# A change to a kernel

A Trainium2 kernel in Tile for eight cores. Each change is traced through the code before it is run; then its result is given, and at the end why.

## The inputs

From the reference program:

~~~python
D_MODEL = 1024
BATCH = 1
SEQ = 256
DEPTH = 2
N_HEADS = 16
HEAD_DIM = D_MODEL // N_HEADS
D_FF = 4 * D_MODEL
N_MIXERS = 2
N_A_LAYERS = (DEPTH + 1) // 2
N_B_LAYERS = DEPTH // 2
NUM_BUCKETS = 32
MAX_DISTANCE = 128
MOBA_BLOCK = 256
MOBA_TOPK = 3
MOBA_Q_CHUNK = 64
DSA_Q_LORA = 256
DSA_KV_LORA = 256
IDX_HEADS = 8
IDX_DIM = 64
DSA_TOPK_MAX = 256
DSA_Q_CHUNK = 128
DSA_IN_DIM = DSA_Q_LORA + DSA_KV_LORA + IDX_DIM + IDX_HEADS
EPS = 1e-6
NEG = -1e30
kernel_name = "hybrid_moba_dsa_decoder"
_drawn_inputs = setup_float32
def setup_float32(seed: int = 0) -> dict:
    key = jax.random.key(0)
    ks = jax.random.split(key, 20)
    D, H, Dh = D_MODEL, N_HEADS, HEAD_DIM
    nrm = lambda k, shape, s: jax.random.normal(k, shape, jnp.float32) * s
    gain = lambda k, shape: 1.0 + 0.05 * jax.random.normal(k, shape, jnp.float32)
    return {
        "x": nrm(ks[0], (BATCH, SEQ, D), 1.0),
        "rel_bias": nrm(ks[1], (NUM_BUCKETS, H), 0.2),
        "ln_attn": gain(ks[2], (DEPTH, D)),
        "ln_mlp": gain(ks[3], (DEPTH, D)),
        "moba_w_qkv": nrm(ks[4], (N_A_LAYERS, D, 3 * D), D ** -0.5),
        "moba_w_o": nrm(ks[5], (N_A_LAYERS, D, D), D ** -0.5),
        "dsa_w_in": nrm(ks[6], (N_B_LAYERS, D, DSA_IN_DIM), D ** -0.5),
        "dsa_g_q": gain(ks[7], (N_B_LAYERS, DSA_Q_LORA)),
        "dsa_g_kv": gain(ks[8], (N_B_LAYERS, DSA_KV_LORA)),
        "dsa_w_uq": nrm(ks[9], (N_B_LAYERS, DSA_Q_LORA, H * Dh), DSA_Q_LORA ** -0.5),
        "dsa_w_qi": nrm(ks[10], (N_B_LAYERS, DSA_Q_LORA, IDX_HEADS * IDX_DIM), DSA_Q_LORA ** -0.5),
        "dsa_w_uk": nrm(ks[11], (N_B_LAYERS, H, Dh, DSA_KV_LORA), DSA_KV_LORA ** -0.5),
        "dsa_w_uv": nrm(ks[12], (N_B_LAYERS, H, DSA_KV_LORA, Dh), DSA_KV_LORA ** -0.5),
        "dsa_w_o": nrm(ks[13], (N_B_LAYERS, H * Dh, D), (H * Dh) ** -0.5),
        "mlp_w_up": nrm(ks[14], (DEPTH, D, D_FF), D ** -0.5),
        "mlp_w_down": nrm(ks[15], (DEPTH, D_FF, D), 0.5 * D_FF ** -0.5),
        "final_norm": gain(ks[16], (D,)),
    }
def setup_float32(seed=0):
    import zlib
    import numpy as np
    out = dict(_drawn_inputs(seed))
    spreads = {}
    factors = {'dsa_g_kv': 3.604}
    for name, (base, spread) in spreads.items():
        noise = np.random.default_rng([zlib.crc32(name.encode()), seed]).standard_normal(out[name].shape)
        drawn = base * np.exp(spread * noise) if base else spread * noise
        out[name] = __import__('jax').numpy.asarray(drawn.astype(out[name].dtype))
    for name, factor in factors.items():
        out[name] = (out[name] * factor).astype(out[name].dtype)
    return out
def setup_inputs():
    return {k: jnp.asarray(v).astype(jnp.bfloat16) for k, v in setup_float32(0).items()}
~~~

## The kernel

This version passes the check below. Parts that the changes do not touch are left out, as marked.

~~~python
import math
import ml_dtypes
import numpy as np
import concourse.bass as bass
from concourse import mybir
BF = mybir.dt.bfloat16
F32 = mybir.dt.float32
A = mybir.AluOpType
AF = mybir.ActivationFunctionType
AX = mybir.AxisListType.X
ALL8 = ("core_a", "core_b", "hbm")
G = [list(range(8))]
NEG = -1e30
EPS = 1e-6
def input_shard_spec():
    return {
        "moba_w_o": (None, None, ALL8),
        "mlp_w_up": (None, None, ALL8),
        "mlp_w_down": (None, ALL8, None),
    }
def _consts():
    eye = np.eye(128, dtype=np.float32)
    j128 = eye[::-1]
    j1 = np.zeros((128, 128), np.float32)
    for half in range(2):
# ... lines 26 to 29 left out
    rep[:32] = np.tile(np.eye(32, dtype=np.float32), (1, 4))
# ... lines 31 to 50 left out
def kernel(tc, ins, outs):
    nc = tc.nc
    E = mybir.EngineType
    with tc.manual_schedule(engines={E.PE, E.Activation, E.DVE}):
        _kernel(tc, nc, ins, outs[0])
def _kernel(tc, nc, ins, out):
# ... lines 57 to 62 left out
    tdram = nc.dram_tensor("bias_scratch", [16, 512], BF)
    tdram2 = nc.dram_tensor("bias_own", [2, 384], BF)
    mm = nc.tensor.matmul
    V, S, PL = nc.vector, nc.scalar, nc.gpsimd
    H2 = range(2)
    with tc.sbuf_pool(name="sb", bufs=1) as pool, tc.sbuf_pool(name="wk", bufs=2) as wk, \
            tc.psum_pool(name="ps", bufs=7) as pp:
        def ps(shape=(128, 512), dt=F32):
            return pp.tile(list(shape), dt, name="ps", tag="ps")
        def T(shape, dt, name, tag=None):
            return pool.tile(list(shape), dt, name=name, tag=tag or name)
        def W(shape, dt, name, bufs=2):
            return wk.tile(list(shape), dt, name=name, tag=name, bufs=bufs)
        def after(load, gate):
            tc.add_manual_dep(
                load.ins, gate.ins.name,
                mybir.DependencyInfo(mybir.DependencyClass.Sync, mybir.DependencyReason.DATA), reason="load order")
        def sync_load(o, i, gate=None):
            d_ = nc.sync.dma_start(out=o, in_=i)
            if gate is not None:
                after(d_, gate)
        zb = T([128, 512], BF, "zb")
        V.memset(zb[:], 0.0)
        pdum = pp.tile([128, 512], F32, name="pdum", tag="pdum", bufs=1)
        def keep_warm(n):
            for _ in range(n):
                mm(pdum[:], zb[:, 0:128], zb[:], start=True, stop=True)
        warm = T([128, 2], F32, "warm")
        V.memset(warm[:], 0.0)
        S.activation(warm[:, 1:2], warm[:, 0:1], AF.Exp)
        xt = [T([128, 1024], BF, f"xt{t}") for t in H2]
        sync_load(xt[0][:], x[0, 0:128, :])
        eyes = T([128, 256], BF, "eyes")
        sync_load(eyes[:], eyes_d[:])
        ident, j128 = eyes[:, 0:128], eyes[:, 128:256]
        rb = T([33, 16], BF, "rb")
        V.memset(rb[32:33], 1.0)
        nc.scalar.dma_start(out=rb[0:32], in_=ins["rel_bias"][:, :])
        oh = T([33, 512], BF, "oh")
        nc.scalar.dma_start(out=oh[:], in_=oh_d[:])
        gl = T([42, 128], BF, "gl")
        nc.scalar.dma_start(out=gl[0:16], in_=ins["ln_attn"][:, :].rearrange("l (k p) -> (l k) p", p=128))
        sync_load(xt[1][:], x[0, 128:256, :])
        pid = nc.sync.partition_id()
        pidv = nc.vector.partition_id()
        wqkv = [T([128, 8, 128], BF, f"wqkv{b}") for b in range(3)]
        def load_qkv(b, gate=None):
            sync_load(wqkv[b][:], ins["moba_w_qkv"][0][:, bass.ds(pid * 128 + b * 1024, 128)]
                      .rearrange("(k p) c -> p k c", p=128), gate)
        onesf = T([128, 128], F32, "onesf")
        V.memset(onesf[:], 1.0)
        mhalf = T([128, 2], F32, "mhalf")
        V.memset(mhalf[:], -0.5)
        epst = T([128, 1], F32, "epst")
        V.memset(epst[:], EPS)
        identf = T([128, 128], F32, "identf")
        V.tensor_copy(identf[:], ident)
        def rsqrt(dst, src):
            n, w = src.shape
            PL.tensor_tensor(dst, src, mhalf[0:n, 0:w], op=A.pow)
        rs = T([128, 2], F32, "rs")
        ss = T([128, 4], F32, "ss")
        pgl, ptb = ps([128, 42], BF), ps([2, 384])
        xp = [[ps([128, 8 // n, 128], BF) for _ in range(n)] for n in (4, 2)]
        gT = T([128, 42], F32, "gT")
        def transpose_x(t):
            for k in range(8):
                nc.tensor.transpose(xp[t][k % len(xp[t])][:, k // len(xp[t])], xt[t][:, k * 128:(k + 1) * 128], ident)
        def square_x(t):
            junk = W([128, 1024], BF, "junk", 1)
            S.activation(junk[:], xt[t][:], AF.Square, accum_out=ss[:, t:t + 1])
        def mean_x(t):
            V.tensor_scalar(ss[:, 2 + t:3 + t], ss[:, t:t + 1], 1.0 / 1024, EPS, op0=A.mult, op1=A.add)
            rsqrt(rs[:, t:t + 1], ss[:, 2 + t:3 + t])
        xT = [[(T([128, 128], BF, f"xh{t}{k}"), T([128, 128], BF, f"xl{t}{k}")) for k in range(8)] for t in H2]
        def split_hi(t, k):
            S.activation(xT[t][k][0][:], xp[t][k % len(xp[t])][:, k // len(xp[t])], AF.Copy, scale=gT[:, k:k + 1])
        def split_lo(t, k):
            V.scalar_tensor_tensor(xT[t][k][1][:], xp[t][k % len(xp[t])][:, k // len(xp[t])], gT[:, k:k + 1], xT[t][k][0][:],
                                   op0=A.mult, op1=A.subtract)
        QT, KT, Vv = [None] * 2, [None] * 2, [None] * 2
        rbc, rd = [None] * 2, [None] * 2
        def row_scale_v(t):
            rd[t] = W([128, 128], F32, "rd")
            V.tensor_scalar(rd[t][:], identf[:], rs[:, t:t + 1], None, op0=A.mult)
        prow = [None] * 2
        def row_scale_mm(t):
            mm(prow[t][:], onesf[:], rd[t][:], start=True, stop=True)
        def row_scale_copy(t):
            rbc[t] = T([128, 128], F32, f"rbc{t}")
            S.copy(rbc[t][:], prow[t][:])
        def project(b, t):
            p = ps([128, 128])
            for k in range(8):
                for e in H2:
                    if b < 2:
                        mm(p[:], wqkv[b][:, k], xT[t][k][e][:], start=k + e == 0, stop=k + e == 8)
                    else:
                        mm(p[:], xT[t][k][e][:], wqkv[2][:, k], start=k + e == 0, stop=k + e == 8)
            return p
        def finish(b, t, p):
            v = T([128, 128], F32, f"qkv{b}{t}")
            if b == 0:
                V.scalar_tensor_tensor(v[:], p[:], 0.125, rbc[t][:], op0=A.mult, op1=A.mult)
                QT[t] = v
            elif b == 1:
                V.tensor_tensor(v[:], p[:], rbc[t][:], op=A.mult)
                KT[t] = v
            else:
                S.activation(v[:], p[:], AF.Copy, scale=rs[:, t:t + 1])
                Vv[t] = v
# ... lines 174 to 190 left out
        def sm_max(t, h, pS):
            nk = 128 * (t + 1)
            V.reduce_max(nms[t][:, h:h + 1], pS[h][:, :nk], axis=AX, negate=True)
        def sm_exp(t, h, pS):
            nk = 128 * (t + 1)
            S.activation(Ps[t][h][:, :nk], pS[h][:, :nk], AF.Exp, bias=nms[t][:, h:h + 1],
                         accum_out=nms[t][:, 2 + h:3 + h])
        def sm_norm(t, h):
            nk = 128 * (t + 1)
            V.reciprocal(nms[t][:, 4 + h:5 + h], nms[t][:, 2 + h:3 + h])
            V.tensor_scalar(Ps[t][h][:, :nk], Ps[t][h][:, :nk], nms[t][:, 4 + h:5 + h], None, op0=A.mult)
        def transpose_p(t):
            for h in H2:
                p = ps([128, 2, 128])
                for kt in range(t + 1):
                    nc.tensor.transpose(p[:, kt], Ps[t][h][:, kt * 128:(kt + 1) * 128], identf[:])
                if h:
                    S.copy(PTs[t][:, h, :t + 1], p[:, :t + 1])
                else:
                    V.tensor_copy(PTs[t][:, h, :t + 1], p[:, :t + 1])
        oTa = []
        def attend(t):
            po = ps([128, 128])
            for h in H2:
                hs = slice(h * 64, h * 64 + 64)
                for kt in range(t + 1):
                    mm(po[hs], Vv[kt][:, hs], PTs[t][:, h, kt], start=kt == 0, stop=kt == t)
            oT = T([128, 2, 128], BF, f"oT{t}")
            S.copy(oT[:, 0], po[:])
            V.tensor_tensor(oT[:, 1], po[:], oT[:, 0], op=A.subtract)
            oa = T([128, 8, 2, 128], BF, f"oTa{t}")
            with tc.collective(replica_groups=G, shared_outs=[oa[:]], sems=1, stream=f"half{t}") as cc:
                inc = cc.remote_dma_broadcast_einops(oa[:], oT[:], remote_sem=cc.sems[0],
                                                     repeat="R p e f -> S p R e f")
                cc.wait_inc(cc.sems[0], inc, acquire=[oa[:]])
            oTa.append(oa)
        keep_warm(3)
        square_x(0)
        transpose_x(0)
        load_qkv(0)
        load_qkv(1)
        rb2 = T([33, 2], BF, "rb2")
        V.tensor_copy(rb2[:], rb[:, bass.ds(pidv * 2, 2)])
        mm(ptb[:], rb2[:], oh[:, 0:384], start=True, stop=True)
        nc.tensor.transpose(pgl[:, 0:16], gl[0:16], ident[0:16, 0:16])
        mean_x(0)
        V.tensor_copy(gT[:, 0:16], pgl[:, 0:16])
        tb2 = T([2, 384], BF, "tb2")
        tcopy = V.tensor_copy(tb2[:], ptb[:])
        nc.sync.dma_start(out=tdram2[:, :], in_=tb2[:])
        transpose_x(1)
        load_qkv(2, tcopy)
        for h in H2:
            s_ = tdram2[h:h + 1, 0:256].copy()
            s_ = bass.AP(tensor=s_.tensor, offset=s_.offset, ap=[[1, 128], [1, 256]])
            nc.sync.dma_start(out=strip[:, h], in_=s_)
        xo = T([128, 2, 128], BF, "xo")
        sync_load(xo[:], x[0][:, bass.ds(pid * 128, 128)].rearrange("(t p) c -> p t c", p=128), tcopy)
        wo1 = T([128, 8, 128], BF, "wo1")
        sync_load(wo1[:], ins["moba_w_o"][0].rearrange("(k p) c -> p k c", p=128), tcopy)
        sync_load(gl[16:32], ins["ln_mlp"][:, :].rearrange("l (k p) -> (l k) p", p=128), tcopy)
        sync_load(gl[32:40], ins["final_norm"][:].rearrange("(k p) -> k p", p=128), tcopy)
        sync_load(gl[40:42], ins["dsa_g_q"][0].rearrange("(k p) -> k p", p=128), tcopy)
        wup = [T([128, 8, 512], BF, f"wup{l}") for l in H2]
        wdn = [T([128, 4, 1024], BF, f"wdn{l}") for l in H2]
        def load_up(l, gate):
            for k in range(4):
                sync_load(wup[l][:, 2 * k:2 * k + 2], ins["mlp_w_up"][l][256 * k:256 * (k + 1), :]
                          .rearrange("(k p) c -> p k c", p=128), gate)
        def load_down(l, gate, js=range(4)):
            for j in js:
                sync_load(wdn[l][:, j], ins["mlp_w_down"][l][128 * j:128 * (j + 1), :], gate)
# ... lines 263 to 265 left out
            split_lo(0, k)
            if k == 1:
                row_scale_v(0)
                row_scale_mm(0)
            if k == 5:
                row_scale_copy(0)
        keep_warm(2)
        p = project(0, 0)
        square_x(1)
        finish(0, 0, p)
        split_hi(1, 0)
        split_hi(1, 1)
        split_lo(1, 0)
# ... lines 279 to 288 left out
        pS, _ = scores(0)
# ... lines 290 to 322 left out
            sm_max(1, h, pS)
            sm_exp(1, h, pS)
        load_up(0, tcopy)
        load_down(0, tcopy, (0, 1))
        load_down(0, s1_mm, (2, 3))
        sm_norm(1, 0)
        sm_norm(1, 1)
        def split_x(src, gcol, i, t):
            xs = T([128, 2, 128], BF, f"xs{i}{t}")
            S.activation(xs[:, 0], src, AF.Copy, scale=gcol)
            V.scalar_tensor_tensor(xs[:, 1], src, gcol, xs[:, 0], op0=A.mult, op1=A.subtract)
            return xs
        def gather_x(xs, i, t):
            xa = T([128, 8, 2, 128], BF, f"xa{i}{t}")
            with tc.collective(replica_groups=G, shared_outs=[xa[:]], sems=1, stream=f"half{t}") as cc:
                inc = cc.remote_dma_broadcast_einops(xa[:], xs[:], remote_sem=cc.sems[0], repeat="R p e f -> S p R e f")
                cc.wait_inc(cc.sems[0], inc, acquire=[xa[:]])
            return xa
        def sum_x(xT_, i, t):
            sq = W([128, 128], F32, "sq")
            S.activation(sq[:], xT_, AF.Square)
            p = ps([1, 128])
            mm(p[:], onesf[:, 0:1], sq[:], start=True, stop=True)
            s1 = T([1, 128], F32, f"s1{i}{t}")
            S.copy(s1[:], p[:])
            s8 = T([8, 128], F32, f"s8{i}{t}")
            so = [s8[:]]
            xw = None
            if i:
                xw = T([128, 8, 16], F32, f"xw{t}")
                so.append(xw[:])
            with tc.collective(replica_groups=G, shared_outs=so, sems=len(so), stream=f"sums{t}") as cc:
                inc2 = cc.remote_dma_broadcast_einops(s8[:], s1[:], remote_sem=cc.sems[0], repeat="R p f -> S (R p) f")
                if i:
                    inc3 = cc.remote_dma_broadcast_einops(
                        xw[:], xT_.rearrange("p (s t) -> p s t", s=8), remote_sem=cc.sems[1],
                        rearrange="R p S t -> S p R t")
                cc.wait_inc(cc.sems[0], inc2, acquire=[s8[:]])
                if i:
                    cc.wait_inc(cc.sems[1], inc3, acquire=[xw[:]])
            return s8, xw
        x1a, s81 = [None] * 2, [None] * 2
        pa = [T([128, 9, 128], F32, f"pa{t}") for t in H2]
        def out_proj(t):
            p = ps([128, 128])
            mm(p[:], xo[:, t], ident, start=True, stop=False)
            for k in range(8):
                for e in H2:
                    mm(p[:], wo1[:, k], oTa[t][:, k, e], start=False, stop=k + e == 8)
            xs = split_x(p[:], gown[:, 0:1], 0, t)
            V.tensor_copy(pa[t][:, 8], p[:])
            x1a[t] = gather_x(xs, 0, t)
        out_proj(0)
        transpose_p(1)
        attend(1)
        s81[0], _ = sum_x(pa[0][:, 8], 0, 0)
        keep_warm(3)
        hT = []
        r2bc = []
        def up0(t, j2):
            p = ps([128, 2, 128])
            for j in H2:
                for k in range(8):
                    for e in H2:
                        c0 = (2 * j2 + j) * 128
                        last = mm(p[:, j], wup[0][:, k, c0:c0 + 128], x1a[t][:, k, e],
                                  start=k + e == 0, stop=k + e == 8)
            js = slice(2 * j2, 2 * j2 + 2)
            hh = hT[t]
            r = W([128, 2, 128], F32, "r")
            S.activation(r[:], p[:], AF.Relu)
            S.activation(hh[:, js, 0], r[:], AF.Square)
            r2 = W([128, 2, 128], F32, "r2")
            V.tensor_tensor(r2[:], r[:], r[:], op=A.mult)
            V.tensor_tensor(hh[:, js, 1], r2[:], hh[:, js, 0], op=A.subtract)
            return last
        def norm2(t):
            p = ps([128, 128])
            mm(p[:], onesf[0:8, :], s81[t][:], start=True, stop=True)
            v = T([128, 128], F32, f"r2bc{t}")
            V.tensor_scalar(v[:], p[:], 1.0 / 1024, EPS, op0=A.mult, op1=A.add)
            V.reciprocal(v[:], v[:])
            r2bc.append(v)
        for t in H2:
            hT.append(T([128, 4, 2, 128], BF, f"hT{t}"))
        gate1a = up0(0, 0)
        out_proj(1)
        x3p = T([128, 2, 2, 8, 64], BF, "x3p", tag="oTa0")
        V.memset(x3p[:].rearrange("p e t m n -> p (e t m n)"), 0.0)
        gate1 = up0(0, 1)
        s81[1], _ = sum_x(pa[1][:, 8], 0, 1)
        win = T([128, 8, 584], BF, "win")
        for k in range(4):
            sync_load(win[:, 2 * k:2 * k + 2], ins["dsa_w_in"][0][256 * k:256 * (k + 1), :]
                      .rearrange("(k p) c -> p k c", p=128), gate1)
        cp = T([128, 576], BF, "cp")
        j1, rep, blk = cp[:, 0:128], cp[0:32, 128:256], cp[0:64, 256:320]
# ... lines 420 to 426 left out
        gk = T([128, 2], BF, "gk")
        sync_load(gk[:], ins["dsa_g_kv"][0].rearrange("(p b) -> p b", b=2), gate1)
        wuq = T([128, 2, 1024], BF, "wuq")
        for c in H2:
            sync_load(wuq[:, c], ins["dsa_w_uq"][0][128 * c:128 * (c + 1), :], gate1)
        wuk = T([128, 8, 256], BF, "wuk")
        for c in H2:
            sync_load(wuk[:, 4 * c:4 * c + 4], ins["dsa_w_uk"][0][8 * c:8 * c + 8]
                      .rearrange("(j a) d c -> (a d) j c", a=2), gate1)
        norm2(0)
        up0(1, 0)
        p = ps([16, 512])
        mm(p[:], rb[:], oh[:], start=True, stop=True)
        tb = T([16, 512], BF, "tb")
        V.tensor_copy(tb[:], p[:])
        nc.sync.dma_start(out=tdram[:, :], in_=tb[:])
        b1 = T([128, 4, 256], BF, "b1")
        for half in H2:
            for g in range(4):
                s_ = tdram[4 * g:4 * g + 1, bass.ds(240 - 128 * half - pid * 16, 256)].copy()
                s_ = bass.AP(tensor=s_.tensor, offset=s_.offset, ap=[[512, 4], [1, 16], [1, 256]])
                nc.sync.dma_start(out=b1[half * 64:(half + 1) * 64, g], in_=s_)
        up0(1, 1)
        norm2(1)
        def down0(t, n):
            p = ps([128, 2, 128])
            for m2 in H2:
                m = 2 * n + m2
                for j in range(4):
                    for e in H2:
                        last = mm(p[:, m2], wdn[0][:, j, m * 128:(m + 1) * 128], hT[t][:, j, e],
                                  start=j + e == 0, stop=j + e == 4)
            V.tensor_tensor(prs[t][:, 2 * n:2 * n + 2], p[:],
                            r2bc[t][:].unsqueeze(1).broadcast_to((128, 2, 128)), op=A.mult)
            return last
        def exchange0(t):
            q = pa[t]
            with tc.collective(replica_groups=G, shared_outs=[q[:, 0:8]], sems=1, stream=f"half{t}") as cc:
                inc = cc.remote_dma_broadcast_einops(q[:, 0:8], prs[t][:], remote_sem=cc.sems[0],
                                                     rearrange="R p S f -> S p R f")
                cc.wait_inc(cc.sems[0], inc, acquire=[q[:, 0:8]])
        prs = [T([128, 8, 128], F32, f"pr{t}") for t in H2]
        for n in range(4):
            down0(0, n)
        exchange0(0)
        x2T = [T([128, 128], F32, f"x2T{t}") for t in H2]
        def reduce2(t, a_, b_):
            V.tensor_reduce(x2T[t][:, a_:b_], pa[t][:, :, a_:b_].rearrange("p r f -> p f r"), axis=AX, op=A.add)
        down0(1, 0)
# ... lines 476 to 486 left out
        gk8 = T([128, 2], F32, "gk8")
# ... lines 488 to 490 left out
        for a_ in H2:
# ... lines 492 to 496 left out
        kiT, kd, pss, ckv = [None] * 2, [None] * 2, [None] * 2, [None] * 2
        ckvT = T([128, 2, 256], BF, "ckvT")
        def key_index(t):
            p = ps([128, 128])
            key_index_mm(t, p, range(8))
            key_index_fin(t, p)
        def key_index_mm(t, p, ks):
            for k in ks:
                for e in H2:
                    g_ = mm(p[:], wki[:, k].rearrange("p a d -> p (a d)"), x2a[t][:, k, e],
                            start=k + e == 0, stop=k + e == 8)
            return g_
        def key_index_fin(t, p):
            v = T([128, 128], F32, f"kiT{t}")
            S.copy(v[:], p[:])
            kiT[t] = v
        def key_norm(t):
            p = ps([128, 1])
            mm(p[:], s82[t][:], onesf[0:8, 0:1], start=True, stop=True)
            r = T([128, 4], F32, f"rk{t}")
            V.tensor_scalar(r[:, 0:1], p[:], 1.0 / 1024, EPS, op0=A.mult, op1=A.add)
            rsqrt(r[:, 1:2], r[:, 0:1])
            pss[t] = r
        def key_diag(t):
            d = T([128, 128], F32, f"kd{t}")
            V.tensor_scalar(d[:], identf[:], pss[t][:, 1:2], None, op0=A.mult)
            kd[t] = d
        def inv_norm(dst, ssq, mx, tmp):
            PL.tensor_scalar(tmp[0], ssq, 1.0 / 256, None, op0=A.mult)
            PL.tensor_scalar(tmp[1], mx, EPS, None, op0=A.mult)
            PL.tensor_tensor(tmp[0], tmp[0], tmp[1], op=A.add)
            rsqrt(dst, tmp[0])
        def latent_mm(t):
            p = ps([128, 256])
            for k in range(8):
                mm(p[:], x2a[t][:, k, 0], win[:, k, 256:512], start=k == 0, stop=k == 7)
            return p
        def latent_sq(t, p):
            sq = W([128, 256], F32, "sqk", 1)
            a = T([128, 4], F32, f"sk{t}")
            S.activation(sq[:], p[:], AF.Square, accum_out=a[:, 0:1])
            inv_norm(a[:, 3:4], a[:, 0:1], pss[t][:, 0:1], (a[:, 1:2], a[:, 2:3]))
            return a
        def latent_fin(t, p, a):
            v = T([128, 256], BF, f"ckv{t}")
            S.activation(v[:], p[:], AF.Copy, scale=a[:, 3:4])
            ckv[t] = v
        def latent_t(t):
            p = ps([128, 2, 128], BF)
            for c in H2:
                nc.tensor.transpose(p[:, c], ckv[t][:, c::2], ident)
            S.copy(ckvT[:, :, t * 128:(t + 1) * 128], p[:])
        x2o = T([128, 8, 2, 32], BF, "x2o")
        s8o = T([8, 32], F32, "s8o")
        def own(t):
            V.tensor_copy(x2o[:, :, :, t * 16:(t + 1) * 16], x2a[t][:, :, :, bass.ds(pidv * 16, 16)])
        for h in H2:
            reduce2(1, 64 * h, 64 * h + 64)
        x2a[1] = gather_x(split_x(x2T[1][:], gown[:, 1:2], 1, 1), 1, 1)
        own(0)
        key_index(0)
        pk0 = latent_mm(0)
        s82[1], xw[1] = sum_x(x2T[1][:], 1, 1)
        key_norm(0)
        a0 = latent_sq(0, pk0)
        V.tensor_copy(s8o[:, 0:16], s82[0][:, bass.ds(pidv * 16, 16)])
        keep_warm(8)
        own(1)
        key_diag(0)
        pq = []
        for c in H2:
            p = ps([128, 32])
            for k in range(8):
                for e in H2:
                    mm(p[:], win[:, k, c * 128:(c + 1) * 128], x2o[:, k, e], start=k + e == 0, stop=k + e == 8)
            pq.append(p)
        cqT = T([128, 2, 2, 32], BF, "cqT")
        for c in H2:
# ... lines 575 to 619 left out
        for t in H2:
# ... lines 621 to 625 left out
            s_ = T([128, 32], F32, f"scT{t}")
            V.tensor_reduce(s_[:], rl[:].rearrange("p a (j q) -> p q (a j)", q=32), axis=AX, op=A.add)
            s4 = T([128, 4, 32], F32, f"scR{t}")
            V.tensor_copy(s4[:], s_[:].unsqueeze(1).broadcast_to((128, 4, 32)))
            scT.append(s4)
        key_diag(1)
        pct = ps([32, 256])
        for k in range(4):
            mm(pct[:], x2o[:, k, 0], win[:, k, 0:256], start=k == 0, stop=False, skip_group_check=True)
        for t in H2:
            mm(psc[:, t * 128:(t + 1) * 128], scT[t][:].rearrange("p r q -> p (r q)"), kd[t][:],
               start=False, stop=t == 1, skip_group_check=True)
        for k in range(4, 8):
            mm(pct[:], x2o[:, k, 0], win[:, k, 0:256], start=False, stop=k == 7, skip_group_check=True)
        pmx = ps([32, 1])
        mm(pmx[:], s8o[:], onesf[0:8, 0:1], start=True, stop=True)
        sw = [T([128, 256], F32, "sw0"), T([128, 256], F32, "sw1")]
        m8 = T([128, 8, 8], F32, "m8")
        cur = psc
        for i in range(8):
            V.max(m8[:, i], cur[:])
            V.match_replace(sw[i % 2][:], m8[:, i], cur[:], -3e38)
            cur = sw[i % 2]
        unsel = T([128, 256], BF, "unsel")
        V.tensor_scalar(unsel[:], cur[:], -2e38, -NEG, op0=A.is_gt, op1=A.mult)
        sqc = T([32, 256], F32, "sqc")
        a = T([32, 8], F32, "sq_")
        S.activation(sqc[:], pct[:], AF.Square, accum_out=a[:, 0:1])
        S.activation(a[:, 1:2], pmx[:], AF.Copy, scale=1.0 / 1024, bias=EPS)
        inv_norm(a[:, 4:5], a[:, 0:1], a[:, 1:2], (a[:, 2:3], a[:, 3:4]))
        latent_fin(0, pk0, a0)
        x2w = T([128, 8, 32], F32, "x2w")
        for t in H2:
            S.copy(x2w[:, :, t * 16:(t + 1) * 16], xw[t][:])
        pk1 = latent_mm(1)
        cqn = T([32, 256], BF, "cqn")
        S.activation(cqn[:], pct[:], AF.Copy, scale=a[:, 4:5])
        a1 = latent_sq(1, pk1)
        latent_t(0)
# ... lines 665 to 677 left out
        latent_fin(1, pk1, a1)
        keep_warm(2)
        qlT = T([128, 2, 8, 2, 32], BF, "qlT", tag="wqkv1")
        for a_ in H2:
            p = ps([128, 2, 8, 32])
            for c in H2:
                for j in range(8):
                    mm(p[:, c, j], wuk[a_ * 64:(a_ + 1) * 64, j, c::2],
                       qnT[a_ * 64:(a_ + 1) * 64, j], start=True, stop=True)
            for c in H2:
                S.activation(qlT[:, c, :, a_], p[:, c], AF.Copy, scale=gk8[:, c:c + 1])
        keep_warm(4)
        latent_t(1)
        qlTf = qlT[:].rearrange("p c j a q -> p c (j a q)")
        p3 = []
        for mh in H2:
            p = ps([128, 4, 32])
            mm(p[:].rearrange("p m t -> p (m t)"), identf[:], x2w[:, 4 * mh:4 * mh + 4].rearrange("p m t -> p (m t)"),
               start=True, stop=False, skip_group_check=True)
            p3.append(p)
        pl, Pg = [], []
# ... lines 699 to 706 left out
        for g in range(4):
            L = W([128, 256], F32, "L", 4)
            V.tensor_tensor_reduce(out=L[:], in0=pl[g][:], in1=unsel[:], scale=1.0, scalar=3e38,
                                   op0=A.add, op1=A.min, accum_out=nm[:, g:g + 1])
            P = W([128, 256], BF, "Pb", 4)
# ... lines 712 to 715 left out
        o2T = T([128, 8, 32], BF, "o2T")
        def norm_p(g):
            V.reciprocal(nm[:, 8 + g:9 + g], nm[:, 4 + g:5 + g])
            V.tensor_scalar(Pg[g][:], Pg[g][:], nm[:, 8 + g:9 + g], None, op0=A.mult)
        def trans_p(g):
            pt = ps([128, 2, 128], BF)
            for t in H2:
                nc.tensor.transpose(pt[:, t], Pg[g][:, t * 128:(t + 1) * 128], ident)
            if g % 2:
                V.tensor_copy(P2T[:, :, g], pt[:])
            else:
                S.copy(P2T[:, :, g], pt[:])
        def mix(gp):
            fs = slice(gp * 256, gp * 256 + 256)
            for c in H2:
                p = ps([128, 256])
                for t in H2:
                    mm(p[:], ckv[t][:, c::2], P2T[:, t].rearrange("p g r -> p (g r)")[:, fs],
                       start=t == 0, stop=t == 1)
                if c:
                    S.activation(olT[:, c, fs], p[:], AF.Copy, scale=gkf[:, c:c + 1])
                else:
                    V.tensor_scalar(olT[:, c, fs], p[:], gkf[:, c:c + 1], None, op0=A.mult)
        def heads(gp):
            p = ps([128, 4, 32])
            for h in range(8 * gp, 8 * gp + 8):
                a_, j = h % 2, h // 2
                for c in H2:
                    mm(p[a_ * 64:(a_ + 1) * 64, j - 4 * gp], wuv[:, h, c], olT[:, c, h * 32:(h + 1) * 32],
                       start=c == 0, stop=c == 1)
            V.tensor_copy(o2T[:, 4 * gp:4 * gp + 4], p[:])
        def project2(kh, mh):
            for m in range(4):
                for k in range(4 * kh, 4 * kh + 4):
                    mm(p3[mh][:, m], wo2[:, k, (4 * mh + m) * 128:(4 * mh + m + 1) * 128], o2T[:, k],
                       start=False, stop=kh == 1 and k == 7, skip_group_check=True)
        norm_p(0)
        trans_p(0)
        norm_p(1)
        trans_p(1)
        norm_p(2)
        mix(0)
        norm_p(3)
        trans_p(2)
        trans_p(3)
        heads(0)
        mix(1)
        project2(0, 0)
        project2(0, 1)
        heads(1)
        project2(1, 0)
        x3a = []
        x3q = x3p[:].rearrange("p e t m (i c) -> p e t m i c", c=4)
        sq = T([128, 8, 32], F32, "tsq")
        def send_x3(mh):
            x3s = T([128, 4, 32], BF, f"x3s{mh}")
            V.tensor_tensor(x3s[:], p3[mh][:],
                            gT[:, 24 + 4 * mh:28 + 4 * mh].unsqueeze(2).broadcast_to((128, 4, 32)), op=A.mult)
            xa = T([128, 8, 4, 32], BF, f"x3a{mh}", tag=f"xa0{mh}")
            with tc.collective(replica_groups=G, shared_outs=[xa[:]], sems=1, stream=f"half{mh}") as cc:
                inc = cc.remote_dma_broadcast_einops(xa[:], x3s[:], remote_sem=cc.sems[0],
                                                     repeat="R p e f -> S p R e f")
                cc.wait_inc(cc.sems[0], inc, acquire=[xa[:]])
            x3a.append(xa)
        def spread_x3(mh):
            S.activation(sq[:, 4 * mh:4 * mh + 4], p3[mh][:], AF.Square)
            for c in (2 * mh, 2 * mh + 1):
                m0 = 2 * (c % 2)
                src = p3[mh][:, m0:m0 + 2].rearrange("p m (t i) -> p t m i", t=2)
                S.copy(x3q[:, 0, :, 2 * c:2 * c + 2, :, c], src)
                V.tensor_tensor(x3q[:, 1, :, 2 * c:2 * c + 2, :, c], src, x3q[:, 0, :, 2 * c:2 * c + 2, :, c],
                                op=A.subtract)
        p4 = [ps([64, 256]) for _ in H2]
        def residual(t):
            for m in range(8):
                for e in H2:
                    mm(p4[t][:, (m % 2) * 128:(m % 2 + 1) * 128], x3p[:, e, t, m], ident,
                       start=m + e == 0, stop=False, skip_group_check=True)
        send_x3(0)
        project2(1, 1)
        send_x3(1)
        for mh in H2:
# ... lines 798 to 800 left out
        r3g = T([128, 2], F32, "r3g")
        def norm3():
            sr = T([128, 32], F32, "tsr")
            V.tensor_reduce(sr[:], sq[:].rearrange("p m t -> p t m"), axis=AX, op=A.add)
            p = ps([16, 2])
            for t in H2:
                mm(p[:, t:t + 1], sr[:, t * 16:(t + 1) * 16], onesf[:, 0:1], start=True, stop=True)
            r3 = T([16, 2], F32, "r3")
            V.tensor_scalar(r3[:], p[:], 1.0 / 1024, EPS, op0=A.mult, op1=A.add)
            V.reciprocal(r3[:], r3[:])
            with tc.collective(replica_groups=G, shared_outs=[r3g[:]], sems=1, stream="norm") as cc:
                inc = cc.remote_dma_broadcast_einops(r3g[:], r3[:], remote_sem=cc.sems[0], repeat="R p f -> S (R p) f")
                cc.wait_inc(cc.sems[0], inc, acquire=[r3g[:]])
        h1 = T([128, 4, 256], BF, "h1", tag="hT0")
        pj = [ps([128, 256]) for _ in range(4)]
        for mh in H2:
            if mh:
                norm3()
            for j in range(4):
                for k in range(4):
                    mm(pj[j][:], wup[1][:, 4 * mh + k, j * 128:(j + 1) * 128],
                       x3a[mh][:, :, k].rearrange("p r (t i) -> p t r i", t=2),
                       start=mh + k == 0, stop=mh + k == 4)
        for j in range(4):
            r = W([128, 256], F32, "r")
            S.activation(r[:], pj[j][:], AF.Relu)
            V.tensor_tensor(h1[:, j], r[:], r[:], op=A.mult)
        residual(0)
        blkf = T([64, 64], F32, "blkf")
        V.tensor_copy(blkf[:], blk)
        pa1 = []
        for t in H2:
            pr1 = T([128, 1024], BF, f"pr1{t}", tag=f"pr{t}")
            for nh in H2:
                pq_ = [ps([128, 256]), ps([128, 256])]
                for n2 in H2:
                    for j in range(4):
                        c0 = nh * 512 + n2 * 256
                        mm(pq_[n2][:], h1[:, j, t * 128:(t + 1) * 128], wdn[1][:, j, c0:c0 + 256],
                           start=j == 0, stop=j == 3)
                S.activation(pr1[:, nh * 512:nh * 512 + 256], pq_[0][:], AF.Copy, scale=r3g[:, t:t + 1])
                V.tensor_scalar(pr1[:, nh * 512 + 256:nh * 512 + 512], pq_[1][:], r3g[:, t:t + 1], None, op0=A.mult)
            q = T([128, 1024], BF, f"pa1{t}", tag=f"xt{t}")
            with tc.collective(replica_groups=G, shared_outs=[q[:]], sems=1, stream=f"half{t}") as cc:
                inc = cc.remote_dma_broadcast_einops(q[:], pr1[:], remote_sem=cc.sems[0],
                                                     rearrange="R (S q) f -> S (R q) f")
                cc.wait_inc(cc.sems[0], inc, acquire=[q[:]])
            pa1.append(q)
        residual(1)
        for t in H2:
            for c in range(4):
                mm(p4[t][:], sel[:, c], pa1[t][:, c * 256:(c + 1) * 256], start=False, stop=c == 3,
                   skip_group_check=True)
            sq4 = T([64, 256], F32, f"sq4{t}")
            r4 = T([64, 4], F32, f"r4{t}")
            S.activation(sq4[:], p4[t][:], AF.Square, accum_out=r4[:, 0:1])
            p = ps([64, 1])
            mm(p[:], blkf[:], r4[:, 0:1], start=True, stop=True)
# ... lines 859 to 863 left out
            with tc.collective(replica_groups=G, shared_outs=[ya[:]], sems=1, stream=f"half{t}") as cc:
                inc = cc.remote_dma_broadcast_einops(ya[:], yt[:], remote_sem=cc.sems[0], repeat="R p f -> S p R f")
                cc.wait_inc(cc.sems[0], inc, acquire=[ya[:]])
            eng = nc.scalar if t else nc.sync
            eng.dma_start(out=out[0][t * 128:(t + 1) * 128, :]
                          .rearrange("(r i) (c f) -> (i c) r f", r=8, c=4), in_=ya[:])
~~~

## The check

Each version is built for the chip and then run in the instruction-level simulator with its race detector on. The run must end, and the outputs must be finite and agree with the reference within bounds. A version can fail by a data race, a semaphore race, a deadlock, NaN or inf, wrong values, a read of memory that it has not written, or a refusal by the build. The simulator fills memory that was never written with NaN and refuses most reads of bytes that still belong to an earlier tile. Tile gives a tile its slot at its first write; tiles of one tag take their slots in the order in which the code first writes them, while other ready work may be reordered; a deadlock over slots is found when the kernel is built. The race detector takes semaphore waits and drains, with what follows from them, as order. Queue order serves between TensorE's matmuls and transposes, except in the row-tile case below; on another engine it does not order a compute instruction's write after an earlier compute instruction's read, whatever the distance. It also counts as data races, when nothing orders them, two engines on one PSUM bank and 32-partition quadrant, reads included; two matmuls from different row tiles of one tiling mode into one bank and quadrant; and two Pool instructions in which different Q7 cores both read or both write the same 16 partitions, the cores being counted from each operand's start partition. A wait on an engine's compute instruction covers its earlier compute instructions. Most reads of SBUF or PSUM bytes last written under another tensor's name are refused, padding included.

## Change 1, to the kernel above

~~~diff
--- before.py
+++ after.py
@@ -98,10 +98,10 @@
         rb = T([33, 16], BF, "rb")
         V.memset(rb[32:33], 1.0)
         nc.scalar.dma_start(out=rb[0:32], in_=ins["rel_bias"][:, :])
+        gl = T([42, 128], BF, "gl")
+        nc.scalar.dma_start(out=gl[0:16], in_=ins["ln_attn"][:, :].rearrange("l (k p) -> (l k) p", p=128))
         oh = T([33, 512], BF, "oh")
         nc.scalar.dma_start(out=oh[:], in_=oh_d[:])
-        gl = T([42, 128], BF, "gl")
-        nc.scalar.dma_start(out=gl[0:16], in_=ins["ln_attn"][:, :].rearrange("l (k p) -> (l k) p", p=128))
         sync_load(xt[1][:], x[0, 128:256, :])
         pid = nc.sync.partition_id()
         pidv = nc.vector.partition_id()
@@ -130,9 +130,9 @@
                 nc.tensor.transpose(xp[t][k % len(xp[t])][:, k // len(xp[t])], xt[t][:, k * 128:(k + 1) * 128], ident)
         def square_x(t):
             junk = W([128, 1024], BF, "junk", 1)
-            S.activation(junk[:], xt[t][:], AF.Square, accum_out=ss[:, t:t + 1])
+            S.activation(junk[:], xt[t][:], AF.Square, scale=1.0 / 32, accum_out=ss[:, t:t + 1])
         def mean_x(t):
-            V.tensor_scalar(ss[:, 2 + t:3 + t], ss[:, t:t + 1], 1.0 / 1024, EPS, op0=A.mult, op1=A.add)
+            PL.tensor_scalar(ss[:, 2 + t:3 + t], ss[:, t:t + 1], EPS, None, op0=A.add)
             rsqrt(rs[:, t:t + 1], ss[:, 2 + t:3 + t])
         xT = [[(T([128, 128], BF, f"xh{t}{k}"), T([128, 128], BF, f"xl{t}{k}")) for k in range(8)] for t in H2]
         def split_hi(t, k):
@@ -224,21 +224,22 @@
                                                      repeat="R p e f -> S p R e f")
                 cc.wait_inc(cc.sems[0], inc, acquire=[oa[:]])
             oTa.append(oa)
-        keep_warm(3)
+        keep_warm(5)
         square_x(0)
         transpose_x(0)
         load_qkv(0)
         load_qkv(1)
         rb2 = T([33, 2], BF, "rb2")
         V.tensor_copy(rb2[:], rb[:, bass.ds(pidv * 2, 2)])
+        nc.tensor.transpose(pgl[:, 0:16], gl[0:16], ident[0:16, 0:16])
         mm(ptb[:], rb2[:], oh[:, 0:384], start=True, stop=True)
-        nc.tensor.transpose(pgl[:, 0:16], gl[0:16], ident[0:16, 0:16])
+        V.tensor_copy(gT[:, 0:16], pgl[:, 0:16])
         mean_x(0)
-        V.tensor_copy(gT[:, 0:16], pgl[:, 0:16])
         tb2 = T([2, 384], BF, "tb2")
         tcopy = V.tensor_copy(tb2[:], ptb[:])
         nc.sync.dma_start(out=tdram2[:, :], in_=tb2[:])
         transpose_x(1)
+        keep_warm(2)
         load_qkv(2, tcopy)
         for h in H2:
             s_ = tdram2[h:h + 1, 0:256].copy()
@@ -269,7 +270,6 @@
                 row_scale_mm(0)
             if k == 5:
                 row_scale_copy(0)
-        keep_warm(2)
         p = project(0, 0)
         square_x(1)
         finish(0, 0, p)
@@ -326,7 +326,6 @@
         load_down(0, tcopy, (0, 1))
         load_down(0, s1_mm, (2, 3))
         sm_norm(1, 0)
-        sm_norm(1, 1)
         def split_x(src, gcol, i, t):
             xs = T([128, 2, 128], BF, f"xs{i}{t}")
             S.activation(xs[:, 0], src, AF.Copy, scale=gcol)
@@ -370,13 +369,15 @@
                 for e in H2:
                     mm(p[:], wo1[:, k], oTa[t][:, k, e], start=False, stop=k + e == 8)
             xs = split_x(p[:], gown[:, 0:1], 0, t)
+            if t == 0:
+                sm_norm(1, 1)
             V.tensor_copy(pa[t][:, 8], p[:])
             x1a[t] = gather_x(xs, 0, t)
         out_proj(0)
         transpose_p(1)
         attend(1)
+        keep_warm(3)
         s81[0], _ = sum_x(pa[0][:, 8], 0, 0)
-        keep_warm(3)
         hT = []
         r2bc = []
         def up0(t, j2):
@@ -410,7 +411,6 @@
         x3p = T([128, 2, 2, 8, 64], BF, "x3p", tag="oTa0")
         V.memset(x3p[:].rearrange("p e t m n -> p (e t m n)"), 0.0)
         gate1 = up0(0, 1)
-        s81[1], _ = sum_x(pa[1][:, 8], 0, 1)
         win = T([128, 8, 584], BF, "win")
         for k in range(4):
             sync_load(win[:, 2 * k:2 * k + 2], ins["dsa_w_in"][0][256 * k:256 * (k + 1), :]
@@ -434,7 +434,6 @@
             sync_load(wuk[:, 4 * c:4 * c + 4], ins["dsa_w_uk"][0][8 * c:8 * c + 8]
                       .rearrange("(j a) d c -> (a d) j c", a=2), gate1)
         norm2(0)
-        up0(1, 0)
         p = ps([16, 512])
         mm(p[:], rb[:], oh[:], start=True, stop=True)
         tb = T([16, 512], BF, "tb")
@@ -446,6 +445,8 @@
                 s_ = tdram[4 * g:4 * g + 1, bass.ds(240 - 128 * half - pid * 16, 256)].copy()
                 s_ = bass.AP(tensor=s_.tensor, offset=s_.offset, ap=[[512, 4], [1, 16], [1, 256]])
                 nc.sync.dma_start(out=b1[half * 64:(half + 1) * 64, g], in_=s_)
+        up0(1, 0)
+        s81[1], _ = sum_x(pa[1][:, 8], 0, 1)
         up0(1, 1)
         norm2(1)
         def down0(t, n):
@@ -516,16 +517,15 @@
             r = T([128, 4], F32, f"rk{t}")
             V.tensor_scalar(r[:, 0:1], p[:], 1.0 / 1024, EPS, op0=A.mult, op1=A.add)
             rsqrt(r[:, 1:2], r[:, 0:1])
+            PL.tensor_scalar(r[:, 2:3], r[:, 0:1], EPS, None, op0=A.mult)
             pss[t] = r
         def key_diag(t):
             d = T([128, 128], F32, f"kd{t}")
-            V.tensor_scalar(d[:], identf[:], pss[t][:, 1:2], None, op0=A.mult)
+            S.activation(d[:], identf[:], AF.Copy, scale=pss[t][:, 1:2])
             kd[t] = d
-        def inv_norm(dst, ssq, mx, tmp):
-            PL.tensor_scalar(tmp[0], ssq, 1.0 / 256, None, op0=A.mult)
-            PL.tensor_scalar(tmp[1], mx, EPS, None, op0=A.mult)
-            PL.tensor_tensor(tmp[0], tmp[0], tmp[1], op=A.add)
-            rsqrt(dst, tmp[0])
+        def inv_norm(dst, msq, emx):
+            PL.tensor_tensor(msq, msq, emx, op=A.add)
+            rsqrt(dst, msq)
         def latent_mm(t):
             p = ps([128, 256])
             for k in range(8):
@@ -534,8 +534,8 @@
         def latent_sq(t, p):
             sq = W([128, 256], F32, "sqk", 1)
             a = T([128, 4], F32, f"sk{t}")
-            S.activation(sq[:], p[:], AF.Square, accum_out=a[:, 0:1])
-            inv_norm(a[:, 3:4], a[:, 0:1], pss[t][:, 0:1], (a[:, 1:2], a[:, 2:3]))
+            S.activation(sq[:], p[:], AF.Square, scale=1.0 / 16, accum_out=a[:, 0:1])
+            inv_norm(a[:, 3:4], a[:, 0:1], pss[t][:, 2:3])
             return a
         def latent_fin(t, p, a):
             v = T([128, 256], BF, f"ckv{t}")
@@ -545,7 +545,8 @@
             p = ps([128, 2, 128], BF)
             for c in H2:
                 nc.tensor.transpose(p[:, c], ckv[t][:, c::2], ident)
-            S.copy(ckvT[:, :, t * 128:(t + 1) * 128], p[:])
+            for c in H2:
+                S.activation(ckvT[:, c, t * 128:(t + 1) * 128], p[:, c], AF.Copy, scale=gk8[:, c:c + 1])
         x2o = T([128, 8, 2, 32], BF, "x2o")
         s8o = T([8, 32], F32, "s8o")
         def own(t):
@@ -560,7 +561,7 @@
         key_norm(0)
         a0 = latent_sq(0, pk0)
         V.tensor_copy(s8o[:, 0:16], s82[0][:, bass.ds(pidv * 16, 16)])
-        keep_warm(8)
+        keep_warm(2)
         own(1)
         key_diag(0)
         pq = []
@@ -629,6 +630,8 @@
             V.tensor_copy(s4[:], s_[:].unsqueeze(1).broadcast_to((128, 4, 32)))
             scT.append(s4)
         key_diag(1)
+        pmx = ps([32, 1])
+        mm(pmx[:], s8o[:], onesf[0:8, 0:1], start=True, stop=True)
         pct = ps([32, 256])
         for k in range(4):
             mm(pct[:], x2o[:, k, 0], win[:, k, 0:256], start=k == 0, stop=False, skip_group_check=True)
@@ -637,8 +640,6 @@
                start=False, stop=t == 1, skip_group_check=True)
         for k in range(4, 8):
             mm(pct[:], x2o[:, k, 0], win[:, k, 0:256], start=False, stop=k == 7, skip_group_check=True)
-        pmx = ps([32, 1])
-        mm(pmx[:], s8o[:], onesf[0:8, 0:1], start=True, stop=True)
         sw = [T([128, 256], F32, "sw0"), T([128, 256], F32, "sw1")]
         m8 = T([128, 8, 8], F32, "m8")
         cur = psc
@@ -650,9 +651,9 @@
         V.tensor_scalar(unsel[:], cur[:], -2e38, -NEG, op0=A.is_gt, op1=A.mult)
         sqc = T([32, 256], F32, "sqc")
         a = T([32, 8], F32, "sq_")
-        S.activation(sqc[:], pct[:], AF.Square, accum_out=a[:, 0:1])
-        S.activation(a[:, 1:2], pmx[:], AF.Copy, scale=1.0 / 1024, bias=EPS)
-        inv_norm(a[:, 4:5], a[:, 0:1], a[:, 1:2], (a[:, 2:3], a[:, 3:4]))
+        S.activation(a[:, 1:2], pmx[:], AF.Copy, scale=EPS / 1024, bias=EPS * EPS)
+        S.activation(sqc[:], pct[:], AF.Square, scale=1.0 / 16, accum_out=a[:, 0:1])
+        inv_norm(a[:, 4:5], a[:, 0:1], a[:, 1:2])
         latent_fin(0, pk0, a0)
         x2w = T([128, 8, 32], F32, "x2w")
         for t in H2:
@@ -684,8 +685,7 @@
                 for j in range(8):
                     mm(p[:, c, j], wuk[a_ * 64:(a_ + 1) * 64, j, c::2],
                        qnT[a_ * 64:(a_ + 1) * 64, j], start=True, stop=True)
-            for c in H2:
-                S.activation(qlT[:, c, :, a_], p[:, c], AF.Copy, scale=gk8[:, c:c + 1])
+            S.copy(qlT[:, :, :, a_], p[:])
         keep_warm(4)
         latent_t(1)
         qlTf = qlT[:].rearrange("p c j a q -> p c (j a q)")
@@ -721,7 +721,7 @@
             pt = ps([128, 2, 128], BF)
             for t in H2:
                 nc.tensor.transpose(pt[:, t], Pg[g][:, t * 128:(t + 1) * 128], ident)
-            if g % 2:
+            if g == 3:
                 V.tensor_copy(P2T[:, :, g], pt[:])
             else:
                 S.copy(P2T[:, :, g], pt[:])
@@ -749,20 +749,15 @@
                 for k in range(4 * kh, 4 * kh + 4):
                     mm(p3[mh][:, m], wo2[:, k, (4 * mh + m) * 128:(4 * mh + m + 1) * 128], o2T[:, k],
                        start=False, stop=kh == 1 and k == 7, skip_group_check=True)
-        norm_p(0)
-        trans_p(0)
-        norm_p(1)
-        trans_p(1)
-        norm_p(2)
+        for g in range(4):
+            norm_p(g)
+            trans_p(g)
         mix(0)
-        norm_p(3)
-        trans_p(2)
-        trans_p(3)
+        mix(1)
         heads(0)
-        mix(1)
+        heads(1)
         project2(0, 0)
         project2(0, 1)
-        heads(1)
         project2(1, 0)
         x3a = []
         x3q = x3p[:].rearrange("p e t m (i c) -> p e t m i c", c=4)
@@ -811,41 +806,48 @@
             with tc.collective(replica_groups=G, shared_outs=[r3g[:]], sems=1, stream="norm") as cc:
                 inc = cc.remote_dma_broadcast_einops(r3g[:], r3[:], remote_sem=cc.sems[0], repeat="R p f -> S (R p) f")
                 cc.wait_inc(cc.sems[0], inc, acquire=[r3g[:]])
-        h1 = T([128, 4, 256], BF, "h1", tag="hT0")
-        pj = [ps([128, 256]) for _ in range(4)]
-        for mh in H2:
-            if mh:
-                norm3()
-            for j in range(4):
-                for k in range(4):
-                    mm(pj[j][:], wup[1][:, 4 * mh + k, j * 128:(j + 1) * 128],
-                       x3a[mh][:, :, k].rearrange("p r (t i) -> p t r i", t=2),
-                       start=mh + k == 0, stop=mh + k == 4)
-        for j in range(4):
-            r = W([128, 256], F32, "r")
-            S.activation(r[:], pj[j][:], AF.Relu)
-            V.tensor_tensor(h1[:, j], r[:], r[:], op=A.mult)
-        residual(0)
+        h1 = T([128, 4, 2, 128], BF, "h1", tag="hT0")
+        for t in H2:
+            pj = [ps([128, 2, 128]) for _ in H2]
+            for mh in H2:
+                if t and mh == 0:
+                    norm3()
+                for j in range(4):
+                    for k in range(4):
+                        mm(pj[j // 2][:, j % 2].rearrange("p (r i) -> p r i", r=8),
+                           wup[1][:, 4 * mh + k, j * 128:(j + 1) * 128],
+                           x3a[mh][:, :, k, t * 16:(t + 1) * 16],
+                           start=mh + k + j % 2 == 0, stop=mh + k == 4, skip_group_check=True)
+            for j2 in H2:
+                r = W([128, 2, 128], F32, "r")
+                S.activation(r[:], pj[j2][:], AF.Relu)
+                V.tensor_tensor(h1[:, 2 * j2:2 * j2 + 2, t], r[:], r[:], op=A.mult)
         blkf = T([64, 64], F32, "blkf")
         V.tensor_copy(blkf[:], blk)
-        pa1 = []
+        pa1 = [T([128, 1024], BF, f"pa1{t}", tag=f"xt{t}") for t in H2]
+        def exchange1(t, nh, fs):
+            q = pa1[t]
+            with tc.collective(replica_groups=G, shared_outs=[q[:, fs]], sems=1, stream=f"half{(t + nh) % 2}") as cc:
+                inc = cc.remote_dma_broadcast_einops(q[:, fs], pr1s[t][:, fs], remote_sem=cc.sems[0],
+                                                     rearrange="R (S q) f -> S (R q) f")
+                cc.wait_inc(cc.sems[0], inc, acquire=[q[:, fs]])
+        pr1s = []
         for t in H2:
             pr1 = T([128, 1024], BF, f"pr1{t}", tag=f"pr{t}")
+            pr1s.append(pr1)
             for nh in H2:
                 pq_ = [ps([128, 256]), ps([128, 256])]
                 for n2 in H2:
                     for j in range(4):
                         c0 = nh * 512 + n2 * 256
-                        mm(pq_[n2][:], h1[:, j, t * 128:(t + 1) * 128], wdn[1][:, j, c0:c0 + 256],
+                        mm(pq_[n2][:], h1[:, j, t], wdn[1][:, j, c0:c0 + 256],
                            start=j == 0, stop=j == 3)
                 S.activation(pr1[:, nh * 512:nh * 512 + 256], pq_[0][:], AF.Copy, scale=r3g[:, t:t + 1])
                 V.tensor_scalar(pr1[:, nh * 512 + 256:nh * 512 + 512], pq_[1][:], r3g[:, t:t + 1], None, op0=A.mult)
-            q = T([128, 1024], BF, f"pa1{t}", tag=f"xt{t}")
-            with tc.collective(replica_groups=G, shared_outs=[q[:]], sems=1, stream=f"half{t}") as cc:
-                inc = cc.remote_dma_broadcast_einops(q[:], pr1[:], remote_sem=cc.sems[0],
-                                                     rearrange="R (S q) f -> S (R q) f")
-                cc.wait_inc(cc.sems[0], inc, acquire=[q[:]])
-            pa1.append(q)
+                if t:
+                    exchange1(t, nh, slice(nh * 512, nh * 512 + 512))
+            if not t:
+                exchange1(t, 0, slice(0, 1024))
         residual(1)
         for t in H2:
             for c in range(4):
~~~

### Trace

1. Hunks in order.
- gl and oh loads swap on the scalar queue.
- square_x takes scale 1/32; mean_x moves to Pool (`ss`).
- keep_warm counts move; the pgl transpose goes before the ptb matmul; the gT copy goes before mean_x.
- sm_norm(1,1) moves into out_proj(0); keep_warm(3) moves.
- `s81[1]` and up0(1,0) move later.
- key_norm gains `r[:, 2:3]`; key_diag goes to ScalarE; inv_norm shrinks; latent_sq takes scale 1/16.
- gk8 scaling moves from qlT to ckvT.
- pmx goes before pct; its EPS factors are folded.
- trans_p engines, and the norm/trans/mix/heads order, change.
- h1 becomes [128, 4, 2, 128] with two pj banks per half; `residual(0)` is deleted; pa1 is exchanged through exchange1, in pieces for t=1.

2. Norm of x: does the new scale keep the mean? Square(x/32) sums to sum(x²)/1024, and Pool then adds EPS, as before. `ss` and `rs` are SBUF, so Pool may touch them. Both Pool instructions start at partition 0, so each core keeps its own 16 partitions. mean_x reads `ss[:, t]`, which square_x writes under the same tile.

3. Front order: pgl reads gl[0:16] and ident, both loaded earlier in the code. ptb reads rb2 and oh, also loaded. Slots follow first writes, pgl then ptb, in separate tiles. `V.tensor_copy(gT[:, 0:16], pgl[:, 0:16])` follows the transpose. Nothing is read before its writer.

4. sm_norm(1,1): out_proj(0) runs it before transpose_p(1), the reader of Ps[1][1], and after sm_exp(1,1). out_proj(1) skips it through `if t == 0`. Normalised exactly once.

5. `s81[1]`: its source pa[1][:, 8] is written in out_proj(1), earlier. Its reader norm2(1) follows up0(1,1), later than the new place. up0(1,0) reads x1a[1] and hT[1], both already made. norm2(0) still comes before norm2(1), so the r2bc append order holds.

6. inv_norm arithmetic. Old: ssq/256 + mx·EPS. New: Square(x/16) sums to ssq/256, and emx is `r[:, 2:3]` = EPS·(mean+EPS), the old product. For cq, `scale=EPS / 1024, bias=EPS * EPS` gives (pmx/1024+EPS)·EPS, also the old product. r[:, 2:3] is written by Pool in key_norm, before latent_sq reads it. The operands are SBUF columns, `msq` and `emx`; pmx, in PSUM, is read by ScalarE only.

7. gk8 move: ckvT partition p, chunk c, holds feature 2p+c, from `ckv[t][:, c::2]`. qlT's chunk c uses `wuk[..., c::2]`, the same features. Scaling the other factor by gk8[:, c] leaves the product the same, apart from bf16 rounding. gk8 is created before key_norm and both latent_t calls; its fill is in omitted lines. Shapes: `qlT[:, :, :, a_]` is [128, 2, 8, 32], equal to p. The readers of ckvT and qlT (699 to 706) are omitted; a plain product of the two is assumed.

8. pmx: s8o's first half is written by the printed copy; the second half is in omitted lines, all of them before this place in the code. In the old order pmx and pct were both live at the end anyway, so peak banks do not rise by pk1's time.

9. Head mixing: mix(0) reads groups 0 and 1 of P2T, mix(1) groups 2 and 3, and all four trans_p calls come first. heads(0) reads olT of j 0 to 3, written by mix(0); heads(1) reads mix(1)'s part. project2(0, ·) reads o2T k 0 to 3, from heads(0); project2(1, 0) comes after heads(1). No read is early.

10. h1 and pj. First trip t=0, mh=0, j=0, k=0: start is 0+0+0==0, true, and clears the bank on four quadrants. j=1, k=0: 0+0+1, false; columns 128 to 255 have clear bits and are overwritten. j=2 starts the second bank; j=3 like j=1. Middle, mh=1, k=0: 1, false, accumulates. Last, mh=1, k=3: stop. The PSUM page of the Trainium skill gives exactly this idiom: `first_mm` once per bank, disjoint columns. Column order r·16+i within t equals the old `p t r i` order. norm3 runs once, at t=1, mh=0; r3g is read only in the pq_ loop afterwards.

11. exchange1: t=0 sends 1024 columns on half0; t=1 sends 0:512 on half1 and 512:1024 on half0. Each slice of pr1s[t] is written by its S and V lines before the send. Each waits on its own semaphore. pa1[t] is filled completely before sel reads it, by the acquires.

12. `residual(0)`: who now opens p4[0]? The old text called `residual(0)` after h1 and `residual(1)` before the sel loop. Each does 16 matmuls into p4[t] with `start=m + e == 0`. The hunk removes the first and adds no call anywhere; the unchanged `residual(1)` handles only p4[1]. Lines 798 to 800 are omitted, but they are unchanged; the printed code had its call for t=0 here.

13. Following p4[0]: `p4 = [ps([64, 256]) for _ in H2]` gives no slot yet. Its first write is now `mm(p4[t][:], sel[:, c], pa1[t]..., start=False, stop=c == 3, skip_group_check=True)`, at t=0, c=0. c=0 to 3 all have start=False, so no matmul clears the bits. skip_group_check silences the group check, so that check should not stop the run.

14. What lies in the slot? First writes of tag ps at the end: two pj (t=0), norm3's p, two pj (t=1), eight pq_ tiles, p4[1], then p4[0]. Over seven slots taken in turn, the seven before p4[0] are p4[1] and the last six pq_, so p4[0] gets the slot of the second pq_ tile. Another free slot would most likely also have held a pq_ tile. A pq_ tile is [128, 256] fp32 and begins with start=True, which leaves bits set on columns 0 to 255 in all four quadrants. p4[0] covers columns 0 to 255 of quadrants 0 and 1, all with set bits.

15. By the PSUM page, a matmul without `first_mm` adds where the bit is set. So c=0 reads 256 columns last written under a pq_ tile's name, and the check refuses such a read. Were it allowed, or the bits clear, p4[0] would still lack the residual x3 of half 0 (and might hold pq_ sums), so the first 128 positions would be wrong.

16. Weighing: steps 2 to 11 close on their lines. The deleted `residual(0)` leaves p4[0] without an opening matmul on every schedule. The first effect met should be the accumulation onto another tile's bytes, ahead of the value comparison. Forecast: refused as a stale read; wrong values are second if the simulator lets the accumulation through. The remaining hope is a call in the omitted lines 798 to 800.

Verdict before the run: it reads memory that it has not written, or goes out of bounds (chance of passing: 5 in 100).

### Result

The version read memory that it had not written, or went out of bounds.

~~~text
concourse.bass_interp.WorkerFailure: Worker process crashed during simulation: 5 (exit code 1), 6 (exit code 1), 7 (exit code 1), 8 (exit code 1)
Worker 5 raised RuntimeError: Attempt to read data for psum tensor ps_1514 (id: 90) accessed memory that's potentially conflicting with
- ps_1673 (line 71, id: 99)
(The other workers' errors are in this exception's `raised`, and on stderr.)
~~~

## Trying a fix

Step 12 names the fault: the deleted `residual(0)` was p4[0]'s opener. ps_1514 (id: 90) fits p4[0], read by the accumulating `sel` matmul; ps_1673 (id: 99), created later, is likely a pq_ tile. The opener returns at its old place, before both bank uses.

~~~diff
--- before.py
+++ after.py
@@ -823,4 +823,5 @@
                 S.activation(r[:], pj[j2][:], AF.Relu)
                 V.tensor_tensor(h1[:, 2 * j2:2 * j2 + 2, t], r[:], r[:], op=A.mult)
+        residual(0)
         blkf = T([64, 64], F32, "blkf")
         V.tensor_copy(blkf[:], blk)
~~~

The first of the 16 matmuls of `residual(0)` starts p4[0]'s bank and gives the tile its slot before any pq_ tile, so the `sel` matmuls accumulate onto its own bytes with the residual included. It holds one of seven slots through the pq_ loop; two pq_ tiles at a time fit in six. What remains is a fault hidden behind the crash, chiefly in the split exchange of pa1[1] or the final values. Chance of passing: 88 in 100.

The patched version passed the check.

The run confirms that restoring `residual(0)` closes the refused read and that the values agree; the patched version was not run on a chip. The patch cures the fault. It gives up the deletion of that call, and `p4[0]` holds a PSUM slot through the `pq_` loop. The call could also stand directly before `residual(1)`. The split `exchange1` was not tested alone.

## Why change 1 failed

The rule comes from the PSUM page of the Trainium skill: a matmul without `first_mm` adds wherever the has_written bit is set, and so reads. Before the change, the `start=m + e == 0` matmul of `residual(0)` protected the `sel` matmuls.

A chip would be harmed (not run): the accumulation would land on stale sums, and the first 128 positions would lack their residual whatever the bits held.

The trace in hindsight. The forecast was right. Steps 12 and 13 decided it, and step 15 added the rule that turns accumulation into a read.

One step is false in a detail: step 14 names the second `pq_` tile, and by its own turn-taking it is the third. The seven first writes before `p4[0]` fill all seven slots, so `p4[0]` takes the slot of the oldest of them, the third `pq_` tile. The slip does not touch the verdict, since every `pq_` tile sets the same bits.

Step 14's turn-taking over seven slots was a guess. If the message's ids count `ps` tiles in the order of their calls, they also make the other tile the third `pq_` one, which fits the guess once it is counted correctly. Steps 7, 8 and 12 leaned on left-out lines. The failing run fits step 12's assumption that no hidden call opens `p4[0]`, and settles step 16's doubt: the stale read is met before any value comparison. The patched version passed the value comparison too, so the rest of the change holds together with the restored call.

To carry over. When a change deletes a call that issues the `start=True` matmul of a PSUM tile, look for what now writes that tile first; if only `start=False` matmuls remain, they add to what the bank's last user left wherever the has_written bits are set, and overwrite where they are clear, and in both cases what the deleted call put in is missing; `skip_group_check=True` may keep the group check silent.
